# A change to a kernel

A Trainium2 kernel in raw Bass. Each change is traced through the code before it is run; then its result is given, and at the end why.

## The inputs

From the reference program:

~~~python
D_MODEL = 1024
BATCH = 1
SEQ = 512
DEPTH = 2
DEC_BATCH = 1
DEC_SEQ = 512
PAST_LEN = 128
GRID_W = 64
EPS = 1e-6
MLA_HEADS = 8
QK_NOPE = 64
QK_ROPE = 32
V_DIM = 64
Q_LORA = 256
KV_LORA = 256
ROPE_THETA = 10000.0
ATTN_BLOCK = 128
MLA_WIDTH = MLA_HEADS * V_DIM
NA_HEADS = 8
NA_DIM = 64
NA_WIN_H = 8
NA_WIN_W = 16
NA_WIDTH = NA_HEADS * NA_DIM
MIX0_WIDTH = MLA_WIDTH + NA_WIDTH
IN0_SIZES = (Q_LORA, KV_LORA, QK_ROPE, NA_WIDTH, NA_WIDTH, NA_WIDTH, MIX0_WIDTH)
IN0_WIDTH = sum(IN0_SIZES)
ML_HEADS = 4
ML_INNER = 2 * D_MODEL
ML_DIM = ML_INNER // ML_HEADS
ML_CONV = 5
QKV_BLOCK = 4
QKV_NB = ML_INNER // QKV_BLOCK
ML_CHUNK = 128
N_EVEN = (DEPTH + 1) // 2
N_ODD = DEPTH // 2
kernel_name = 'hybrid_mla_natten_mlstm_encoder'
~~~

The reference program's inputs, by name, type and shape:

~~~text
x_prompt: float32 [1, 512, 1024]
x_sample: float32 [1, 512, 1024]
c_prompt: float32 [1, 1024]
c_sample: float32 [1, 1024]
g_norm: float32 [2, 1024]
w_ada: float32 [2, 1024, 3072]
b_ada: float32 [2, 3072]
g_final: float32 [1024]
w_in0: float32 [1, 1024, 3104]
g_qlat: float32 [1, 256]
g_kvlat: float32 [1, 256]
w_uq: float32 [1, 256, 768]
w_ukv: float32 [1, 256, 1024]
na_rpb: float32 [1, 8, 15, 31]
w_out0: float32 [1, 1024, 1024]
w_in1: float32 [1, 1024, 4096]
conv_w: float32 [1, 5, 2048]
conv_b: float32 [1, 2048]
w_q: float32 [1, 512, 4, 4]
w_k: float32 [1, 512, 4, 4]
w_v: float32 [1, 512, 4, 4]
w_gate: float32 [1, 6144, 16]
b_gate: float32 [1, 16]
g_mh: float32 [1, 2048]
skip: float32 [1, 2048]
w_out1: float32 [1, 2048, 1024]
~~~

## The kernel

This version passes the check below. Parts that the changes do not touch are left out, as marked.

~~~python
from collections import namedtuple
import concourse.bass as bass
from concourse import mybir
F32 = mybir.dt.float32
F32R = mybir.dt.float32r
ALU = mybir.AluOpType
ACT = mybir.ActivationFunctionType
AX = mybir.AxisListType
P = 128
D = 1024
T = 512
G = 2
DC = D // P
TM = T // P
EPS = 1e-6
LAT = 256
HEADS = 8
NOPE, ROPE, VD = 64, 32, 64
QK = NOPE + ROPE
NA_D = 64
GRID_W = 64
ROWS = T // GRID_W
WIN_W = 16
INNER = 2048
IC = INNER // P
ML_H = 4
HC = IC // ML_H
ML_D = INNER // ML_H
TAPS = 5
NEG = -1e30
RPB_R, RPB_C = 15, 31
PADW = 128
BANDS = 14
VA = dict(c=(0, 16), gn=(16, 32), bada=(32, 80), gfin=(80, 88), gq=(88, 90), gkv=(90, 92), convb=(92, 108))
VB = dict(convw=(0, 80), gmh=(80, 96), skip=(96, 112))
CONST = {}
_at = 0
for _n, _w in (("ident", P), ("blk", 32), ("ones", P), ("mf", 1), ("mb", 1), ("eps", 1), ("one", 1), ("mhalf", 1), ("pad", 3),
               ("perm", P), ("cos", T), ("sin", T), ("dmf", P), ("dmb", P), ("band", GRID_W), ("sel", 40)):
    CONST[_n] = (_at, _at + _w)
    _at += _w
CONST_W = _at
CONST_EARLY = CONST["perm"][0]
FOLD_QKV, FOLD_GATE, FOLD_BIF, FOLD_W = 0, 3 * 64, 3 * 64 + 3 * 16 * 16, 3 * 64 + 3 * 16 * 16 + 2
B_LAT, B_NAQK, B_NAV, B_KR = 0, 4, 12, 16
B_GATE, B_OUT0 = 17, 25
B_ZEARLY, B_XM, B_Z, B_OUT1 = 33, 35, 49, 65
B_END = 81
# ... lines 49 to 55 stand in the diff
    g_s=16, g_skx=16, g_t=16, g_tr=16, g_u=16, g_v=16, g_vf=16, g_vh=16, g_xh=16, g_xs=16, h_hi=16, h_lo=16, h_scaled=16,
    kr_done=1, lat_ln=2, lat_ms=2, lat_ready=4, lat_rstd=2, lat_sq=4, ln_done=1, ms_full=2, naqk_hi=8, naqk_lo=8, nav_full=4, nav_out=4,
    nx_add=7, nx_ln=1, nx_ms=1, nx_sq=8, rstd_done=2, sg_done=8, sg_in0=64, sg_in1=64, sg_out0=64, sg_out1=64, shl=2,
    sq_added=14, sq_done=16, t2_band=8, t2_in0=64, t2_in1=64, t2_out=128, t2_raw0=128, t2_raw1=128, up_hi=8, up_lo=8, u_hi=16, u_lo=16, u_z=16,
    up_in=32, w_lo=81, x_back=16, x_gfin=8, x_out=16, x_upd=16, y_hi=8, y_lo=8, z_bias=1, z_in0=128, z_in1=128, z_norm=2,
    z_out0=128, z_out1=128, z_sg=16)
Group = namedtuple("Group", "a_sync a_gpsimd a_tensor a_scalar a_vector e_sync e_gpsimd e_tensor e_scalar e_vector act_split dve_split stream_weights"
                           " dve_h act_h n_square n_gpsimd n_tensor n_rstd fin_tensor fin_rstd fin_scale fin_out")
def out1_block(b):
    quad, n = divmod(b - B_OUT1, 8)
    return 4 * quad + n % 4, n // 4
def trunk(nc, xs, rows_in, fold_in, w_ada, blocks_in, up_q, up_kv, rpb_pad, const_in, out):
    a_rows = nc.dram_tensor("a_rows", (2 * ML_H, T), F32, kind="Internal").ap()
    z_kept = nc.dram_tensor("z_kept", (IC, P, T), F32, kind="Internal").ap()
    sg_kept = nc.dram_tensor("sg_kept", (DC, P, T), F32, kind="Internal").ap()
    x_kept = nc.dram_tensor("x_kept", (P, DC * T), F32, kind="Internal").ap()
    t2_masked = nc.dram_tensor("t2_masked", (HEADS, P, BANDS * GRID_W), F32, kind="Internal").ap()
    sems = {}
    def sem(name):
        if name not in sems:
            sems[name] = nc.alloc_semaphore(name)
        return sems[name]
    free = [0]
    nc.alloc_sbuf_tensor("arena", [P, 53200], F32)
    arena_at = nc.sbuf_base - 4 * 53200
    def take(n, at=None):
        lo = free[0] if at is None else at
        if at is None:
            free[0] += (n + 7) // 8 * 8
        assert lo + n <= 53200, (lo, n)
        return nc.alloc_sbuf_tensor_at(f"at_{lo}_{n}", [P, n], F32, offset=arena_at + 4 * lo)[:, :]
    def chunks(ap, w):
        return ap.rearrange("p (c w) -> p c w", w=w)
    def take_r(name, n, at=None):
        lo = free[0] if at is None else at
        if at is None:
            free[0] += n
        assert lo + n <= 53200, (name, lo, n)
        return nc.alloc_sbuf_tensor_at(name, [P, n], F32R, offset=arena_at + 4 * lo)[:, :]
    const = take(CONST_W)
    def cst(name, rows=P):
        a, b = CONST[name]
        return const[0:rows, a:b]
    ident = cst("ident")
    vecA, vecB = take(P), take(P)
    mod = take(2 * 24 * G).rearrange("p (l c g) -> p l c g", l=2, g=G)
    scl = take(2 * DC * G).rearrange("p (l c g) -> p l c g", l=2, g=G)
    siluc = take(DC * G)
    bif = take(2)
    shl = take_r("shl", 2 * DC).rearrange("p (k s) -> p k s", s=2)
    zb = take(2)
    Gt = chunks(take(IC * P), P)
    BDv = chunks(take(IC * P), P)
    Weff = chunks(take(2 * IC * 32), 32)
    xT_lo = free[0]
    xT = chunks(take(DC * T), T)
    htmp_lo = free[0]
    htmp = chunks(take(2 * T), T)
    rstd_lo = free[0]
    rstd = take(T)
    whi = take_r("w_hi", PAIRS * DC * P).rearrange("p (s k n) -> p s k n", s=PAIRS, k=DC)
    wlo = take_r("w_lo", PAIRS * DC * P).rearrange("p (s k n) -> p s k n", s=PAIRS, k=DC)
    ring_lo = free[0]
    wring = take(SLOTS * DC * P).rearrange("p (s k n) -> p s k n", s=SLOTS, k=DC)
    acc_lo = free[0]
    acc = take(T)
    LAYER = free[0]
    def at_layer():
        free[0] = LAYER
    at_layer()
    X = take(3 * IC * P).rearrange("p (w c m) -> p w c m", w=3, m=P)
    ada_w = [take(4 * T, at=LAYER + n * T) for n in (12, 16, 20, 24, 36, 40, 44, 48)]
    free[0] = LAYER + 28 * T
    rows = chunks(take(2 * P), P)
    fold_src = take(FOLD_W)
    Araw = fold_src[:, FOLD_QKV:FOLD_GATE].rearrange("p (w c i) -> p w c i", w=3, i=4)
    wg = chunks(fold_src[:, FOLD_GATE:FOLD_BIF], 16)
    assert free[0] <= LAYER + 32 * T
    def pair(name, hi_at, lo_at, n=DC):
        return (chunks(take_r(name + "_hi", n * T, at=hi_at), T), chunks(take_r(name + "_lo", n * T, at=lo_at), T))
# ... lines 136 to 163 left out
    def by_token(at):
        return take(4 * T, at=at).rearrange("p (m h d) -> p m h d", m=TM, h=HEADS)
# ... lines 166 to 169 left out
    kcat = chunks(take(8 * T, at=K0), T)
# ... lines 171 to 375 left out
    def group(g):
        def at(name, n):
            return PER_GROUP[name] * g + n
        def wait_split(pe, b):
            pe.wait_ge(sem("w_lo"), at("w_lo", b + 1))
        def act_split(act, b):
# ... lines 382 to 385 left out
            if n >= PAIRS:
                act.wait_ge(sem("blk_done"), n - PAIRS + 1)
            act.activation(whi[:, n % PAIRS], wring[:, n % SLOTS], ACT.Copy).then_inc(sem("w_hi"), 1)
# ... lines 389 to 439 left out
        def pe_project_two(pe, b, outs, src, h_use):
            steps = [(e, k) for k in range(DC - 2) for e in range(2)] + [(0, DC - 2), (0, DC - 1), (1, DC - 2), (1, DC - 1)]
            for e, k in steps:
# ... lines 443 to 448 left out
                if k == DC - 1:
                    last.then_inc(sem("blk_done"), 1)
        def pe_project(pe, b, out_ap, src):
# ... lines 452 to 455 left out
            last.then_inc(sem("blk_done"), 1)
# ... lines 457 to 498 left out
        def a_sync(sp):
# ... lines 500 to 502 left out
            def bias_tables(h):
                if h < HEADS:
# ... lines 505 to 514 left out
            for b in range(B_OUT0):
                if b == 1:
                    if g == 0:
                        sp.wait_ge(sem("p_fold"), IC)
                    else:
                        sp.wait_ge(sem("blk_done"), B_END * g + 1)
                    latent_weights()
                if g == 0 and 5 <= b < 5 + 2 * (HEADS + 1) and b % 2:
# ... lines 523 to 532 left out
            if g == 0:
                sp.wait_ge(sem("t2_out"), at("t2_out", 16 * HEADS))
# ... lines 535 to 537 left out
        def a_gpsimd(pool):
# ... lines 539 to 542 left out
            for h in range(HEADS):
# ... lines 544 to 546 left out
        def a_tensor(pe):
            def token_major(c):
                if c == 0:
                    pe.wait_ge(sem("rstd_done"), at("rstd_done", 1))
                pe.wait_ge(sem("a_dve" if c % 2 else "a_act"), at("a_dve" if c % 2 else "a_act", 2 + c // 2 + 1))
# ... lines 552 to 557 left out
            def bank_free(b):
                if b < B_NAQK:
                    pe.wait_ge(sem("a_dve" if b % 2 else "a_act"), at("a_dve" if b % 2 else "a_act", b // 2 + 1))
                elif b < B_NAV:
                    pe.wait_ge(sem("naqk_lo"), at("naqk_lo", b - B_NAQK + 1))
                elif b < B_KR:
                    pe.wait_ge(sem("a_dve" if b % 2 else "a_act"), at("a_dve" if b % 2 else "a_act", 2 + (b - B_NAV) // 2 + 1))
# ... lines 565 to 603 left out
        def a_vector(dve):
            for b in range(B_OUT0):
                if b < B_NAQK and b % 2:
                    dve.wait_ge(sem("blk_done"), at("blk_done", b + 1))
                    dve.tensor_copy(lat[:, b], ps(b % 4)).then_inc(sem("a_dve"), 1)
# ... lines 609 to 615 left out
                if B_NAV <= b < B_KR and b % 2:
                    dve.wait_ge(sem("blk_done"), at("blk_done", b + 1))
                    dve.tensor_copy(navT[:, (b - B_NAV) % 2], ps(b % 4)).then_inc(sem("a_dve"), 1)
# ... lines 619 to 636 left out
                    groups[g - 1].fin_scale(dve, b - 4)
                if g == 0:
                    if b == 12:
                        ada_evict(dve, 1)
                    if b == 13:
                        ada_add(dve, 1)
                    if b == B_OUT0 - 2:
                        ada_evict(dve, 2)
                    if b == B_OUT0 - 1:
                        ada_add(dve, 2)
        def a_scalar(act):
            def nav_evict(c):
                act.wait_ge(sem("nav_full"), at("nav_full", c + 1))
                act.activation(nav[:, :, 2 * c:2 * c + 2], ps(7 if c % 2 else 4).rearrange("p (m h d) -> p m h d", m=TM, h=2),
                               ACT.Copy).then_inc(sem("nav_out"), 1)
            for b in range(B_OUT0):
                if b == 3 and g:
                    groups[g - 1].fin_rstd(act, FIN_BANK)
                if b == B_NAQK + 2:
                    for c in range(4):
                        act.wait_ge(sem("a_dve" if c % 2 else "a_act"), at("a_dve" if c % 2 else "a_act", c // 2 + 1))
                        act.activation(lsq[:, c], lat[:, c], ACT.Square).then_inc(sem("lat_sq"), 1)
                if b == B_NAV:
                    for n in range(2):
                        act.wait_ge(sem("lat_ms"), at("lat_ms", n + 1))
                        act.activation(lnl[:, n], ps(5 + n), ACT.Ln, bias=cst("eps"), scale=1.0 / LAT)\
                            .then_inc(sem("lat_ln"), 1)
                    for n in range(2):
                        act.wait_ge(sem("lat_ln"), at("lat_ln", n + 1))
                        act.activation(lrs[:, n], lnl[:, n], ACT.Exp, scale=-0.5).then_inc(sem("lat_rstd"), 1)
                if b < B_NAQK and b % 2 == 0:
                    act.wait_ge(sem("blk_done"), at("blk_done", b + 1))
                    act.activation(lat[:, b], ps(b % 4), ACT.Copy).then_inc(sem("a_act"), 1)
                if B_NAQK <= b < B_NAV:
                    n = b - B_NAQK
                    act.wait_ge(sem("blk_done"), at("blk_done", b + 1))
                    if n < 4:
                        act.activation(naq[0][:, n], ps(b % 4), ACT.Copy, scale=NA_D ** -0.5).then_inc(sem("naqk_hi"), 1)
                    else:
                        act.activation(nak[0][:, n - 4], ps(b % 4), ACT.Copy).then_inc(sem("naqk_hi"), 1)
                if B_NAV <= b < B_KR and b % 2 == 0:
                    act.wait_ge(sem("blk_done"), at("blk_done", b + 1))
                    act.activation(navT[:, (b - B_NAV) % 2], ps(b % 4), ACT.Copy).then_inc(sem("a_act"), 1)
                if b == B_KR:
                    act.wait_ge(sem("blk_done"), at("blk_done", b + 1))
                    act.activation(kr[0:32, :], ps(b % 4)[0:32], ACT.Copy).then_inc(sem("kr_done"), 1)
                if b >= B_GATE:
                    c = b - B_GATE
                    act.wait_ge(sem("blk_done"), at("blk_done", b + 1))
                    if c == 0 and g:
                        act.wait_ge(sem("fin_y"), DC * g)
                    if c >= 2:
                        act.wait_ge(sem(f"sg_out{c % 2}"), at(f"sg_out{c % 2}", 16 * (c // 2)))
                    act.activation(sg_new[:, c % 2], ps(b % 4), ACT.Silu).then_inc(sem("sg_done"), 1)
                act_split(act, b + PAIRS)
                if B_NAV + 2 <= b < B_NAV + 2 + TM:
                    nav_evict(b - B_NAV - 2)
                if B_GATE <= b < B_GATE + 4:
                    if b == B_GATE:
                        act.wait_ge(sem("up_in"), at("up_in", 32))
                        if g:
                            act.wait_ge(sem("y_out"), 16 * DC * g)
                        else:
                            act.wait_ge(sem("h_scaled"), DC)
                        act.wait_ge(sem("lat_ready"), at("lat_ready", 4))
                    for n in (b - B_GATE, b - B_GATE + 4):
                        act.activation(up_pieces[n][1], up_pieces[n][0], ACT.Copy).then_inc(sem("up_hi"), 1)
        QS = QK ** -0.5
        J_KR, J_QPE, J_QN, J_QR, J_KN, J_END = 0, 1, 3, 7, 9, 13
        def b_bank(n):
            return ps((n + 4) % 8 if n < 8 else n - 8)
        def b_scalar(act):
            for n in range(2):
                act.wait_ge(sem("b_full"), at("b_full", J_QPE + n + 1))
                act.activation(qpe[:, n], b_bank(J_QPE + n), ACT.Copy, scale=QS).then_inc(sem("b_act"), 1)
            for p in range(4):
                act.wait_ge(sem("b_full"), at("b_full", J_QN + p + 1))
                for e in range(2):
                    act.activation(qcat[0:64, 2 * p + e], b_bank(J_QN + p)[64 * e:64 * e + 64], ACT.Copy, scale=QS)\
                        .then_inc(sem("b_act"), 1)
# ... lines 717 to 722 stand in the diff
        def b_vector(dve):
            if g == 0:
                dve.wait_ge(sem("const_in"), 16)
                dve.wait_ge(sem("t2_out"), 16 * HEADS)
            dve.wait_ge(sem("b_full"), at("b_full", J_KR + 1))
            dve.tensor_tensor(t1[0:32, 2], b_bank(J_KR)[0:32], cst("sin", 32), ALU.mult).then_inc(sem("b_t1"), 1)
            dve.wait_ge(sem("b_t1"), at("b_t1", 1))
            dve.wait_ge(sem("b_t0"), at("b_t0", 1))
            dve.tensor_tensor(kcat[64:96, 0], t0[0:32, 2], t1[0:32, 2], ALU.add).then_inc(sem("b_kpe"), 1)
            for k in range(2):
                dve.wait_ge(sem("b_full"), at("b_full", J_QR + k + 1))
                dve.tensor_tensor(t1[:, k], b_bank(J_QR + k), cst("sin"), ALU.mult).then_inc(sem("b_t1"), 1)
            for h in range(HEADS):
                k, lo = h // 4, 32 * (h % 4)
                dve.wait_ge(sem("b_t1"), at("b_t1", 2 + k))
# ... lines 738 to 744 stand in the diff
                        .then_inc(sem("b_kn"), 1)
        def b_gpsimd(pool):
            pool.wait_ge(sem("b_full"), at("b_full", J_KR + 1))
            for n in range(2):
                pool.wait_ge(sem(f"sg_out{n}"), at(f"sg_out{n}", 16 * (DC // 2)))
            pool.tensor_tensor(t0[0:32, 2], kr[0:32, :], cst("cos", 32), ALU.mult).then_inc(sem("b_t0"), 1)
            for k in range(2):
                pool.wait_ge(sem("b_act"), at("b_act", k + 1))
                pool.tensor_tensor(t0[:, k], qpe[:, k], cst("cos"), ALU.mult).then_inc(sem("b_t0"), 1)
        def b_tensor(pe):
            pe.wait_ge(sem("up_lo"), at("up_lo", 8))
            if g == 0:
                pe.wait_ge(sem("const_in"), 16)
            perm0 = CONST["perm"][0]
            for n in range(J_END):
                o = b_bank(n)
                if g == 0 and n == TURN_BANK[2] - 4:
                    pe.wait_ge(sem("mod_set"), 5)
                if n == 4:
                    pe.wait_ge(sem("sg_done"), at("sg_done", DC))
                if 8 <= n < 11:
                    pe.wait_ge(sem("b_act"), at("b_act", 2 + 2 * (n - 4 - J_QN + 1)))
                elif n == 11:
                    pe.wait_ge(sem("b_t1"), at("b_t1", 2))
                elif n == 12:
                    pe.wait_ge(sem("b_t1"), at("b_t1", 1))
                if n == J_KR:
                    last = pe.matmul(o[0:32], const[0:32, perm0:perm0 + 32], kr[0:32, :], start=True, stop=True)
                elif J_QR <= n < J_KN:
                    pe.wait_ge(sem("b_act"), at("b_act", n - J_QR + 1))
                    last = pe.matmul(o, cst("perm"), qpe[:, n - J_QR], start=True, stop=True)
                else:
                    w, lo, c = (uq_r, 512 + (n - J_QPE) * P, 0) if n < J_QN else (uq_r, (n - J_QN) * P, 0) if n < J_QR \
                        else (ukv_r, (n - J_KN) * P, 2)
                    for k in range(2):
                        last = three(pe, o, (w[0][:, k, lo:lo + P], w[1][:, k, lo:lo + P]), (lat_r[0][:, c + k], lat_r[1][:, c + k]),
                                     k == 0, k == 1)
                last.then_inc(sem("b_full"), 1)
        HALVES = 2 * HEADS * 2
        def attention_pair(j):
            quad, e = divmod(j, 2)
            return 2 * (quad // 2) + e, quad % 2
        LT, LV, LO = 3, 4, 5
        MLA_END = HALVES // 2
        def s_bank(j):
            return 2 * (j % 2)
        V_BANK = (6, 7, 6, 7)
        def c_sync(sp):
            def bias(h):
                if h >= 2:
                    sp.wait_ge(sem("c_max"), at("c_max", MLA_END + 4 * ((h - 2) // 2) + 2 + h % 2 + 1))
                sp.dma_start(T2[:, h % 2], t2_masked[h]).then_inc(sem(f"t2_in{h % 2}"), 16)
            def gate(c):
                if c >= 2:
                    sp.wait_ge(sem("d_tmp"), at("d_tmp", c - 1))
                sp.dma_start(sg0[:, c % 2], sg_kept[c]).then_inc(sem(f"sg_in{c % 2}"), 16)
            sp.wait_ge(sem("b_qr"), at("b_qr", HEADS))
            for c in range(2):
                gate(c)
            sp.wait_ge(sem("b_full"), at("b_full", J_END))
            sp.wait_ge(sem("b_v"), at("b_v", TM))
            for h in range(2):
                bias(h)
            sp.dma_start(xT, xs[g]).then_inc(sem("xT_in"), 16)
            for c in range(2, 5):
                gate(c)
            for h in range(2, HEADS):
                bias(h)
                if h % 2:
                    gate(5 + (h - 3) // 2)
        def c_tensor(pe):
            def latent_values(m):
                if m >= 2:
                    pe.wait_ge(sem("b_v"), at("b_v", m - 1))
                tok = slice(m * P, (m + 1) * P)
                for k in range(2):
                    last = three(pe, ps(V_BANK[m]), (lat_r[0][:, 2 + k, tok], lat_r[1][:, 2 + k, tok]),
                                 (ukv_r[0][:, k, 512:1024], ukv_r[1][:, k, 512:1024]), k == 0, k == 1)
                last.then_inc(sem("b_vf"), 1)
            def score_pair(j):
                u, half = attention_pair(j)
                if j == 0:
                    pe.wait_ge(sem("b_qr"), at("b_qr", HEADS))
# ... lines 828 to 836 stand in the diff
                    m = 2 * half + e
                    last = pe.matmul(ps(s_bank(j) + e), qcat[0:QK, u, m * P:(m + 1) * P], kcat[0:QK, u],
                                     start=True, stop=True)
                last.then_inc(sem("c_s"), 1)
            def score_quad(j):
                u, half = attention_pair(j)
                n = (u - HEADS) // 2
                if j == MLA_END:
                    pe.wait_ge(sem("c_exp"), at("c_exp", j))
                else:
                    pe.wait_ge(sem("c_max"), at("c_max", j))
                for m in range(2):
                    col = (2 * half + m) * P
                    for s, (a, b) in enumerate(((0, 0), (0, 1), (1, 0))):
                        for e in range(2):
                            r = 64 * e
                            last = pe.matmul(ps(s_bank(j + e) + m), naq[a][r:r + 64, n, col:col + P], nak[b][r:r + 64, n],
                                             start=(s == 0), stop=(s == 2))
                            if m == 1 and s == 2:
                                last.then_inc(sem("c_s"), 1)
            def turn(j):
# ... lines 858 to 864 stand in the diff
                        for e in range(2):
                            col = 2 * P * (s % 2) + P * e
                            last = pe.transpose(ps(4 + q)[:, col:col + P], Pt[:, j % 4, e, s * P:(s + 1) * P], ident)
                    last.then_inc(sem("c_t"), 1)
            def values_of_two(j):
                u, half = attention_pair(j)
                n = u // 2
                if j == 1:
                    pe.wait_ge(sem("b_v"), at("b_v", TM))
                if half == 0 and n >= 2:
                    pe.wait_ge(sem("d_tmp"), at("d_tmp", n - 1))
                v = vmla if u < HEADS else nav
                pe.wait_ge(sem("c_pa"), at("c_pa", j + 1))
                for s in range(TM):
                    if s == 2:
                        pe.wait_ge(sem("c_pd"), at("c_pd", j + 1))
                    for e in range(2):
                        last = pe.matmul(ps(6 + n % 2)[64 * e:64 * e + 64, 2 * P * half:2 * P * half + 2 * P],
                                         v[:, s, (2 * n + e) % HEADS], PT[(j - 1 + e) % 4][:, 2 * P * s:2 * P * s + 2 * P],
                                         start=(s == 0), stop=(s == TM - 1))
                        if s == TM - 1:
                            last.then_inc(sem("c_pv"), 1)
            for i in range(HALVES + LV):
                if i < MLA_END:
                    score_pair(i)
                    if i < TM:
                        latent_values(i)
                elif i < HALVES and i % 2 == 0:
                    score_quad(i)
                if LT <= i < HALVES + LT:
                    turn(i - LT)
                if i == HALVES + LV - 1:
                    for k in range(3):
                        out0(pe, 0, k)
                if i >= LV and i % 2:
                    values_of_two(i - LV)
            for j, part in ((0, range(3, 7)), (1, range(3)), (0, (7,)), (1, range(3, DC))):
                for k in part:
                    out0(pe, j, k)
            for j in range(2, DC):
                for k in range(DC):
                    out0(pe, j, k)
        def c_vector(dve):
            def lo_o(c):
                dve.wait_ge(sem("d_hi"), at("d_hi", c + 1))
                dve.tensor_tensor(o_D[1][:, c], otmp[c % 2], o_D[0][:, c].bitcast(F32), ALU.subtract).then_inc(sem("d_o"), 1)
            for i in range(HALVES + 7):
                if i >= 8 and i % 4 == 0:
                    c = i // 4 - 2
                    dve.wait_ge(sem("c_pv"), at("c_pv", 4 * c + 4))
                    dve.wait_ge(sem(f"sg_in{c % 2}"), at(f"sg_in{c % 2}", 16 * (c // 2 + 1)))
                    dve.tensor_tensor(otmp[c % 2], ps(6 + c % 2), sg0[:, c % 2], ALU.mult).then_inc(sem("d_tmp"), 1)
                if i >= 10 and i % 4 == 2:
                    lo_o(i // 4 - 2)
                if i < HALVES:
                    u, half = attention_pair(i)
                    dve.wait_ge(sem("c_s"), at("c_s", i + 1))
                    if u < HEADS:
                        dve.tensor_reduce(nmx[:, 2 * i:2 * i + 2], ps2(i % 2).rearrange("p (e t) -> p e t", e=2), AX.X,
                                          ALU.max, negate=True).then_inc(sem("c_max"), 1)
                    else:
                        h = u - HEADS
                        if half == 0:
                            dve.wait_ge(sem(f"t2_in{h % 2}"), at(f"t2_in{h % 2}", 16 * (h // 2 + 1)))
                        dve.wait_ge(sem("c_t"), at("c_t", 2 * (i - 3)))
                        for e in range(2):
                            col = 6 - 2 * (2 * half + e)
                            bias = T2[:, h % 2].rearrange("p (e k) -> p e k", k=GRID_W)[:, col:col + ROWS, ::-1]
                            last = dve.tensor_tensor_reduce(chunks(Pt[:, i % 4, e], GRID_W),
                                                            chunks(ps(s_bank(i) + e), GRID_W), bias, -1.0, 3.0e38,
                                                            ALU.add, ALU.min, nmx[:, 2 * i + e:2 * i + e + 1])
                        last.then_inc(sem("c_max"), 1)
                if 1 <= i < HALVES + 1:
                    j = i - 1
                    dve.wait_ge(sem("c_exp"), at("c_exp", j + 1))
                    dve.reciprocal(rinv[:, 2 * j:2 * j + 2], rsum[:, 2 * j:2 * j + 2]).then_inc(sem("c_ri"), 1)
                if LT <= i < HALVES + LT:
                    j = i - LT
                    dve.wait_ge(sem("c_t"), at("c_t", 2 * j + 2))
                    if j >= 4:
                        dve.wait_ge(sem("c_pv"), at("c_pv", j - 3))
                    dve.tensor_copy(PT[j % 4][:, T:2 * T], ps(5)).then_inc(sem("c_pd"), 1)
        def c_scalar(act):
            for i in range(HALVES + LO + 1):
                if i >= 9 and i % 4 == 1:
                    c = i // 4 - 2
                    act.wait_ge(sem("d_tmp"), at("d_tmp", c + 1))
                    act.activation(o_D[0][:, c], otmp[c % 2], ACT.Copy).then_inc(sem("d_hi"), 1)
                if i < TM:
                    act.wait_ge(sem("b_vf"), at("b_vf", i + 1))
                    act.activation(vmla[:, i], ps(V_BANK[i]).rearrange("p (h d) -> p h d", d=VD), ACT.Copy).then_inc(sem("b_v"), 1)
                if LT <= i < HALVES + LT:
# ... lines 957 to 960 left out
                    act.activation(PT[j % 4][:, 0:T], ps(4), ACT.Copy).then_inc(sem("c_pa"), 1)
                if i < HALVES:
                    u = attention_pair(i)[0]
                    act.wait_ge(sem("c_max"), at("c_max", i + 1))
                    if i == 3:
                        act.wait_ge(sem("b_vf"), at("b_vf", TM))
                    if i >= 4:
                        act.wait_ge(sem("c_t"), at("c_t", 2 * (i - 3)))
                    for e in range(2):
                        n = 2 * i + e
                        if u < HEADS:
# ... lines 972 to 985 left out
        def out0(pe, j, k):
# ... lines 987 to 997 left out
            if k == DC - 1:
                last.then_inc(sem("blk_done"), 1)
        def d_tensor(pe):
            for c in range(2):
# ... lines 1002 to 1016 left out
                last.then_inc(sem("blk_done"), 1)
        def d_vector(dve):
            dve.wait_ge(sem("shl"), at("shl", 1))
            dve.tensor_tensor(shl[:, :, 1], mod[:, 1, 0:DC, g], shl[:, :, 0].bitcast(F32), ALU.subtract).then_inc(sem("shl"), 1)
            for j in range(DC):
                dve.wait_ge(sem("blk_done"), at("blk_done", B_OUT0 + j + 1))
# ... lines 1023 to 1032 left out
        def d_scalar(act):
            for j in range(DC):
# ... lines 1035 to 1037 left out
                act.activation(y_E[0][:, j], xT[:, j], ACT.Copy, scale=scl[:, 1, j, g:g + 1]).then_inc(sem("y_hi"), 1)
# ... lines 1039 to 1061 left out
        def pe_first_two(pe):
            for e, part in ((0, range(6)), (1, range(4)), (0, (6, 7)), (1, range(4, DC))):
# ... lines 1064 to 1069 left out
                if k == DC - 1:
                    last.then_inc(sem("blk_done"), 1)
        def act_up(act):
# ... lines 1073 to 1086 left out
            for c in range(IC):
                act.wait_ge(sem("blk_done"), at("blk_done", B_XM + c + 1))
                act.activation(xm[:, c], up_bank(c), ACT.Copy).then_inc(sem("e_xm"), 1)
# ... lines 1090 to 1095 left out
        def dve_up(dve):
# ... lines 1097 to 1099 left out
            dve.wait_ge(sem("blk_done"), at("blk_done", B_ZEARLY + 2))
            dve.tensor_reduce(zb, ps(Z_BANK + 2)[:, 0:4].rearrange("p (e s) -> p e s", s=2), AX.X, ALU.add).then_inc(sem("z_bias"), 1)
            for c in range(2):
                dve.wait_ge(sem("blk_done"), at("blk_done", B_ZEARLY + c + 1))
# ... lines 1104 to 1249 left out
        def e_tensor(pe):
# ... lines 1251 to 1332 left out
            def out1(b):
# ... lines 1334 to 1344 left out
                last.then_inc(sem("blk_done"), 1)
# ... lines 1346 to 1384 left out
        def e_scalar(act):
            def hi_keys(h):
                for c in range(HC):
# ... lines 1388 to 1392 left out
                    act.activation(kks[0][:, c], ps(c + (4 if h else 0)), ACT.Copy).then_inc(sem("g_kh"), 1)
            def hi_values(h):
                for i, n in enumerate(V_ORDER[h]):
                    act.wait_ge(sem("g_vf"), at("g_vf", 4 * h + i + 1))
                    act.activation(Vs[0][:, n], ps(4 + n), ACT.Copy).then_inc(sem("g_vh"), 1)
# ... lines 1398 to 1416 left out
            def hi_u(h, part=range(HC)):
                act.wait_ge(sem("g_tr"), at("g_tr", 4 * h + 4))
                for c in part:
                    n = h * HC + c
                    act.wait_ge(sem("u_z"), at("u_z", n + 1))
                    act.activation(u_H[0][:, n], xc[:, n], ACT.Copy).then_inc(sem("u_hi"), 1)
# ... lines 1423 to 1426 left out
            for c in range(2, IC):
                if c == 2:
                    act_silu(act, IC - 1)
                if c == 4:
                    act.wait_ge(sem("f_pe"), at("f_pe", 1))
                    act.activation(gate_part, ps(GATE_BANK), ACT.Copy).then_inc(sem("f_sc"), 1)
                act.wait_ge(sem("blk_done"), at("blk_done", B_Z + c + 1))
# ... lines 1434 to 1456 left out
            for h in range(ML_H):
# ... lines 1458 to 1460 left out
                for s in range(TM):
                    act.wait_ge(sem("g_t"), at("g_t", 4 * h + s + 1))
                    act.activation(pts[0][:, s], ps(4 + s), ACT.Copy).then_inc(sem("g_ph"), 1)
# ... lines 1464 to 1481 left out
            for b in range(B_TAIL + 1, B_END):
# ... lines 1483 to 1497 left out
                if half:
# ... lines 1499 to 1503 left out
                    act.activation(xT[:, j], xT[:, j], ACT.Copy, scale=va("gfin", j)).then_inc(sem("x_gfin"), 1)
        def e_vector(dve):
# ... lines 1506 to 1656 left out
            for b in range(B_TAIL + 2, B_END):
# ... lines 1658 to 1664 left out
                if half:
                    dve.wait_ge(sem("blk_done"), at("blk_done", b + 1))
# ... lines 1667 to 1786 left out
def by_part(w, parts):
    import numpy as np
    w = w.reshape(2, P, HEADS, -1)
    both = np.concatenate([w[..., a:e].reshape(2, P, -1) for a, e in parts], axis=2)
# ... lines 1791 to 1799 left out
def padded(rpb):
    import numpy as np
    c = np.zeros((HEADS * RPB_R, PADW), np.float32)
    lo = GRID_W - WIN_W
    c[:, lo:lo + RPB_C] = rpb.reshape(HEADS * RPB_R, RPB_C)[:, ::-1]
# ... lines 1805 to 1825 left out
~~~

## The check

Each version is built for the chip and then run in the instruction-level simulator with its race detector on. The run must end, and the outputs must be finite and agree with the reference within bounds. A version can fail by a data race, a semaphore race, a deadlock, NaN or inf, wrong values, a read of memory that it has not written, or a refusal by the build. The simulator fills memory that was never written with NaN and refuses most reads of bytes that still belong to an earlier tile.

## Change 1, to the kernel above

~~~diff
--- before.py
+++ after.py
@@ -49,7 +49,7 @@
 SLOTS = 3
 PAIRS = 2
 PER_GROUP = dict(
-    a_act=4, a_dve=4, b_act=10, b_full=13, b_kn=8, b_kpe=1, b_kpes=7, b_qr=8, b_t0=3, b_t1=3, b_v=4, b_vf=4, blk_done=81,
+    a_act=4, a_dve=4, b_act=10, b_full=13, b_kn=4, b_kn_act=4, b_kpe=1, b_kpes=7, b_qr=8, b_t0=3, b_t1=3, b_v=4, b_vf=4, blk_done=81,
     c_exp=32, c_max=32, c_nrm=32, c_pa=32, c_pd=32, c_pv=32, c_ri=32, c_s=32, c_t=64, d_hi=8, d_o=8, d_tmp=8, e_conv=80, e_xc=16,
     e_xm=16, f_colc=2, f_dve=9, f_pe=3, f_row=4, f_sc=4, fin_ms=1, fin_rs=1, fin_y=8, g_Am=8, g_D=56, g_P=32, g_Pn=16,
     g_ab=128, g_ar=16, g_dve=80, g_fac=32, g_hn=16, g_kf=16, g_kh=16, g_kk=16, g_mv=16, g_num=16, g_ph=16, g_pt=16, g_rs=16,
@@ -717,6 +717,10 @@
             act.wait_ge(sem("b_kpe"), at("b_kpe", 1))
             for h in range(1, HEADS):
                 act.activation(kcat[64:96, h], kcat[64:96, 0], ACT.Copy).then_inc(sem("b_kpes"), 1)
+            for p in range(2, 4):
+                act.wait_ge(sem("b_full"), at("b_full", J_KN + p + 1))
+                for e in range(2):
+                    act.activation(kcat[0:64, 2 * p + e], b_bank(J_KN + p)[64 * e:64 * e + 64], ACT.Copy).then_inc(sem("b_kn_act"), 1)
             if g == 0:
                 act.wait_ge(sem("mod_set"), MOD_SET)
             act.activation(shl[:, :, 0], mod[:, 1, 0:DC, g], ACT.Copy).then_inc(sem("shl"), 1)
@@ -738,7 +742,7 @@
                 dve.wait_ge(sem("b_t0"), at("b_t0", 2 + k))
                 dve.tensor_tensor(qcat[64:96, h], t0[lo:lo + 32, k], t1[lo:lo + 32, k], ALU.add)\
                     .then_inc(sem("b_qr"), 1)
-            for p in range(4):
+            for p in range(2):
                 dve.wait_ge(sem("b_full"), at("b_full", J_KN + p + 1))
                 for e in range(2):
                     dve.tensor_copy(kcat[0:64, 2 * p + e], b_bank(J_KN + p)[64 * e:64 * e + 64])\
@@ -828,9 +832,11 @@
                     pe.wait_ge(sem("b_kpes"), at("b_kpes", HEADS - 1))
                     pe.wait_ge(sem("b_act"), at("b_act", 2 + HEADS))
                 if j == 1:
-                    pe.wait_ge(sem("b_kn"), at("b_kn", 6))
+                    pe.wait_ge(sem("b_kn"), at("b_kn", 4))
+                    pe.wait_ge(sem("b_kn_act"), at("b_kn_act", 2))
                 if half == 0:
-                    pe.wait_ge(sem("b_kn"), at("b_kn", u // 2 * 2 + 2))
+                    done = "b_kn" if u < 4 else "b_kn_act"
+                    pe.wait_ge(sem(done), at(done, u % 4 // 2 * 2 + 2))
                 if j >= 2:
                     pe.wait_ge(sem("c_exp"), at("c_exp", j - 1))
                 for e in range(2):
@@ -858,7 +864,7 @@
                 pe.wait_ge(sem("c_nrm"), at("c_nrm", j + 1))
                 for q in range(2):
                     if j == 0:
-                        pe.wait_ge(sem("b_kn"), at("b_kn", HEADS))
+                        pe.wait_ge(sem("b_kn_act"), at("b_kn_act", 4))
                     if j >= 1:
                         pe.wait_ge(sem("c_pd" if q else "c_pa"), at("c_pd" if q else "c_pa", j))
                     for s in (2 * q, 2 * q + 1):
~~~

### Trace

**Step 1. Hunks.**
- Hunk 1: `b_kn=8` becomes `b_kn=4`, and `b_kn_act=4` is new. This sets the per-group base in `at(name, n)`.
- Hunk 2: `b_scalar` gains a loop over p = 2, 3. It waits on `b_full`, reads `b_bank(J_KN + p)`, writes `kcat[0:64, 4..7]` and increments `b_kn_act`. It stands between the `b_kpes` copies and the `mod_set` wait.
- Hunk 3: the key loop in `b_vector` shrinks to p = 0, 1.
- Hunk 4: `score_pair` at j == 1 waits for `b_kn` 4 and `b_kn_act` 2. The half == 0 wait chooses a semaphore by u.
- Hunk 5: `turn(0)` waits for `b_kn_act` 4 in place of `b_kn` HEADS.

**Step 2. Counts.** DVE increments `b_kn` for p = 0, 1 and e = 0, 1, so 4 per group. ACT increments `b_kn_act` 4 times. Both agree with PER_GROUP. At g = 1, `at("b_kn_act", 2)` is 6 and `at("b_kn", 4)` is 8, and totals after both groups are 8 and 8. Each semaphore has one incrementing engine, and the ScalarE and VectorE queues are strict FIFO, so no wait can be met by a foreign increment. `sem()` allocates the new name on first use. Any use of `b_kn` in left-out lines cannot be seen.

**Step 3. Banks.** `b_bank(n)` gives n = 0 bank 4, n = 1, 2 banks 5, 6, n = 3..6 banks 7, 0, 1, 2, n = 7, 8 banks 3, 0, and n = 9..12 banks 1, 2, 3, 4. DVE therefore keeps banks 1, 2 and ACT takes banks 3, 4. ACT waits for `b_full` at 9+2+1 = 12 for p = 2, the increment after the n = 11 matmuls, and 13 for p = 3. The indices are right.

Could ACT read bank 3 while DVE still reads the older n = 7 result there? PE waits before n = 11 for `b_t1` 2. The increments are 1 for KR, 2 for k = 0 (bank 3), 3 for k = 1, so DVE has left bank 3 before PE overwrites it. Bank 4 has `b_t1` 1 before n = 12, which covers the KR read. DVE's key copies touch banks 1 and 2 only. The collision rule in the Trainium skill's PSUM page, per bank and quadrant, is not met by this pair of engines.

**Step 4. PE overwriting the banks in phase c.**
- j = 0: `s_bank(0)` = 0, banks 0 and 1. u = 0, so the wait is `b_kn` 0+2 = 2: p = 0 in bank 1 has been read in both partition halves. Bank 0 last held n = 8, read by DVE before `b_t1` 3, and `b_qr` 8 follows that.
- `latent_values(0)` writes bank 6, formerly n = 2, covered by `b_act` 10; `latent_values(1)` writes bank 7, formerly n = 3, likewise.
- j = 1: banks 2 and 3. `b_kn` 4 covers p = 1 in bank 2, and `b_kn_act` 2 covers p = 2 in bank 3. The old single wait for 6 covered exactly these.
- turn(0): banks 4 and 5. `b_kn_act` 4 covers both halves of bank 4. Bank 5 held n = 1, read under `b_act` 1.
- No PE write reaches bank 4 between n = 12 and turn(0): scores use banks 0..3 and latent values 6, 7.

**Step 5. Head readiness.** `kcat[0:QK, u]` needs partitions 0..63 of head u. u // 2 is p.
- u = 0, 1: `b_kn` 2. u = 2, 3 (j = 4, 5): u % 4 // 2 * 2 + 2 = 4, `b_kn` 4.
- u = 4, 5 (j = 8, 9): `b_kn_act` 2, which is p = 2. u = 6, 7 (j = 12, 13): 4, which is p = 3.
- half == 1, for instance j = 2 with u = 0 or j = 15 with u = 7, follows the same head's half 0 in PE's order, where the wait already stood.
Partitions 64..95 come from the `b_kpes` 7 wait at j = 0, with head 0 behind `b_kpe`, which ACT awaited first. Every head has its writer named before its first read.

**Step 6. Is ACT's new write to kcat ordered with older owners of those bytes?** The previous contents at K0 are partly in left-out lines. DVE, at g = 0, waits for `t2_out`, which suggests an alias. ACT has no such wait of its own. It does wait for `b_kpe` 1, however, incremented by a DVE instruction behind `const_in`, `t2_out` and `b_t0`. After that point the old DVE copies gained only `b_full`, the t1 results and pool's two later t0 products. ACT holds `b_full` 12 itself, which carries PE's progress. Pool's later instructions write only t0. So what ordered DVE's write against earlier engines and DMAs also orders ACT's. The neighbouring `kcat[64:96, h]` writes are on disjoint partitions.

**Step 7. Does the longer ACT queue close a cycle?** ACT now waits for `b_full` 13 before `shl` and before phase c. PE's path to 13 needs `sg_done`, `b_act` 8 at n = 9, 10 at n = 10, `b_t1` 2 and at g = 0 `mod_set` 5. `b_act` reaches 10 before ACT's `b_kpe` wait. `b_t1` 2 needs DVE past its add, which needs pool's `b_t0` 1, from `kr` and the sg DMAs. DVE needs nothing from the new copies in phase b: `b_qr` hangs on t0 and t1 alone. None of these wait for `shl` or `b_kn_act`. PE at j = 1 needs `b_kn_act` 2, which ACT issues before `b_vf` 1 is awaited in `c_scalar`. No cycle appears.

**Step 8. What did the removed DVE waits protect?** DVE no longer waits for `b_full` 12 and 13. Its first phase c action waits for `c_s` 1, incremented by a PE matmul after n = 12 in PE order, and matmuls complete in program order. `c_sync` has its own `b_full` J_END and `b_v` TM waits. ACT's `shl` write moves later; its consumer `d_vector` waits for `shl` 1 by name. Nothing loses an ordering.

**Step 9. Legality and values.** The operand is `b_bank(..)[64*e:64*e+64]` into `kcat[0:64, ..]`, fp32 PSUM to fp32 SBUF. Starts are 0 or 64 in, 0 out, and 64 partitions wide; ScalarE may read PSUM and write SBUF. Copy without a scale keeps the value the DVE copy had, in fp32 compute. kcat comes from `take`, plain F32, so no rounding producer is required.

**Step 10. Weighing.** No fault emerges. The riskiest new access is ACT's read of bank 4 for p = 3 against PE's transpose in turn(0), closed by `pe.wait_ge(sem("b_kn_act"), at("b_kn_act", 4))`. Bank 3 is closed by the wait for 2 at j = 1. The remaining doubt is an unseen use of `b_kn` or an unseen alias of kcat. The forecast is a pass.

Verdict before the run: it passes the check (chance of passing: 93 in 100).

### Result

The version passed the check.

## Why change 1 passed

A near version failed with a data race:

~~~text
PsumBankConflict: PSUM bank conflict (core 0): PE WRITE(ps1) and the earlier DVE READ(ps1) both use PSUM bank 2, partitions 0-31, and nothing orders them: the earlier instruction is DVE instruction #193 and engine PE is only synchronized with DVE instructions through #192.
Prior Instruction I-12424 : DVE TensorCopy wait:S[b_full]>=11 out=[dt.float32@at_43200_4096_108_set+1024:[[4096, 64], [1, 512]]] in=[dt.float32@ps1_set:[[1024, 64], [1, 512]]]  update:S[b_kn]++1
[cut]
~~~

From that version to this one:

~~~diff
--- before.py
+++ after.py
@@ -833,4 +833,5 @@
                     pe.wait_ge(sem("b_act"), at("b_act", 2 + HEADS))
                 if j == 1:
+                    pe.wait_ge(sem("b_kn"), at("b_kn", 4))
                     pe.wait_ge(sem("b_kn_act"), at("b_kn_act", 2))
                 if half == 0:
~~~

The easiest place to break is bank 2 at j = 1. DVE still copies keys for p = 0 and 1 out of `b_bank(9)` and `b_bank(10)`, banks 1 and 2; ACT now takes banks 3 and 4. `score_pair(1)` writes banks 2 and 3, so it must follow both engines. `pe.wait_ge(sem("b_kn"), at("b_kn", 4))` covers bank 2, and the `b_kn_act` 2 wait covers bank 3.

The near version lacks only the `b_kn` line. Job j = 1 has u = 1 and half 0, so its other wait asks `b_kn` for only 2. The message agrees: DVE #193 waits `b_full` >= 11, which is p = 1, reads bank 2 and writes at element +1024, head 2. PE is synchronized only through #192, which by the count is the second p = 0 copy. Head 2's own wait for 4 comes at j = 4.

In the kernel before the change all eight copies ran on DVE, so `at("b_kn", 6)` implied the first four. The `b_kn_act` count implies nothing about DVE's key copies, for which ACT does not wait. The rule that decides is the message's: accesses by two engines to one bank and the same partitions must be ordered. The PSUM page of the Trainium skill states it too, per bank and quadrant, and says the hardware does not arbitrate. The near version on a chip: not run.

The trace in hindsight. The forecast was right. Step 4 decided it: it gave j = 1 banks 2 and 3, assigned `b_kn` 4 to p = 1 in bank 2 and `b_kn_act` 2 to p = 2 in bank 3, and noted that the old wait for 6 covered both. The near run confirms the first pairing. Step 6 rested partly on left-out lines about the older owners of the `kcat` bytes, though its argument through `b_kpe` uses printed waits. The pass settles that doubt, and step 2's about unseen uses of `b_kn`, for the simulator only.

To carry over. When copies that one engine counted on a single semaphore are split over two engines, list for each old wait every PSUM bank it freed. Check that the new waits cover each engine's share before the next write, because one engine's count no longer by itself implies the other's.
